# A change to a kernel

A Trainium2 kernel in Tile. Each change is traced through the code before it is run; then its result is given, and at the end why.

## The inputs

From the reference program:

~~~python
D_MODEL = 1024
BATCH = 1
SEQ = 512
DEPTH = 1
HEAD_DIM = 64
N_HEADS_NSA = 8
N_KV_NSA = 2
GROUP_NSA = N_HEADS_NSA // N_KV_NSA
N_HEADS_FOX = 8
MIX_WIDTH = (N_HEADS_NSA + N_HEADS_FOX) * HEAD_DIM
NSA_Q_W = N_HEADS_NSA * HEAD_DIM
NSA_KV_W = N_KV_NSA * HEAD_DIM
FOX_W = N_HEADS_FOX * HEAD_DIM
PROJ_SIZES = (NSA_Q_W, NSA_KV_W, NSA_KV_W, NSA_KV_W, NSA_KV_W, NSA_KV_W, NSA_KV_W,
              3 * N_HEADS_NSA, FOX_W, FOX_W, FOX_W, N_HEADS_FOX)
IN_WIDTH = sum(PROJ_SIZES)
D_FF = 2816
D_PLE = 256
ROPE_THETA = 500000.0
ROT_DIM = HEAD_DIM // 4
CMP_BLOCK = 32
CMP_STRIDE = 16
CMP_HIDDEN = 256
SEL_BLOCK = 64
SEL_TOPK = 16
WINDOW = 512
NSA_Q_BLOCK = 32
FOX_Q_BLOCK = 128
FORCED_SCORE = 1e6
EPS = 1e-6
NEG = -1e30
N_META = 16
HGRN_HEADS = 8
HGRN_EXPAND = 128
HGRN_FDIM = HGRN_HEADS * HGRN_EXPAND
HGRN_VDIM = D_MODEL
HGRN_HEAD_V = HGRN_VDIM // HGRN_HEADS
CONV_DIM = D_MODEL
CONV_WIDTH = 3
FFN_CONV_WIDTH = 3
CHUNK = 64
IN_TOTAL = sum(IN_SIZES)
def setup_inputs(seed=0):
    out = dict(first_inputs(seed))
    for name, value in second_inputs(seed + 1).items():
        if name != "x":
            out[name + "_2"] = value
    return out
def setup_inputs(seed=0):
    import zlib
    import numpy as np
    out = dict(_drawn_inputs(seed))
    spreads = {}
    factors = {'q_norm_nsa': 2.757,
     'k_norm_cmp': 3.819,
     'k_norm_slc': 5.796,
     'k_norm_win': 6.628,
     'cmp_pos_k': 8.0,
     'cmp_pos_v': 3.469,
     'ffn2_norm': 3.491,
     'ple_gate_norm': 6.872,
     'ple_norm': 2.844,
     'lb_param_2': 8.0,
     'attn_norm_w_2': 4.246,
     'hgrn_norm_w_2': 61.747,
     'ffn_norm_w_2': 26.692,
     'ffn_conv_b_2': 40.075,
     'final_norm_w_2': 7.79}
    for name, (base, spread) in spreads.items():
        noise = np.random.default_rng([zlib.crc32(name.encode()), seed]).standard_normal(out[name].shape)
        drawn = base * np.exp(spread * noise) if base else spread * noise
        out[name] = jnp.asarray(drawn.astype(out[name].dtype))
    for name, factor in factors.items():
        out[name] = (out[name] * factor).astype(out[name].dtype)
    return out
~~~

## The kernel

This version passes the check below. Parts that the changes do not touch are left out, as marked.

~~~python
from contextlib import ExitStack
import numpy as np
import concourse.bass as bass
import concourse.tile as tile
from concourse import mybir
FT = mybir.dt.float32
FR = mybir.dt.float32r
AF = mybir.ActivationFunctionType
OP = mybir.AluOpType
AX = mybir.AxisListType
SEQ, DM, DFF, META = 512, 1024, 2816, 16
T2 = SEQ + META
PRE = 4
CUT = META - PRE
TN = SEQ + PRE
TC = TN + 4
KB = DM // 128
FB = DFF // 128
HB = FB // 2
EPS = 1e-6
BIG = 1e30
LEVELS = (16, 8, 4, 2, 1)
NS, NZ, NPROB = 10, 3, 6
HALF_GROUPS = {"kk": (768, 1024), "qa0": (0, 128), "cc": (512, 640), "qa1": (256, 384), "vf0": (2328, 2456),
               "vf1": (2584, 2712), "kf0": (1816, 1944), "qf0": (1304, 1432), "kf1": (2072, 2200), "qf1": (1560, 1688)}
ATT_ORDER = ["cc", "kk", "qa0", "cmp_k", "qa1", "cmp_v", "kf0", "qf0", "kf1", "qf1", "vf0", "vf1"]
PCOLS = [("ffn1_norm", 8), ("mix_norm", 8), ("ffn2_norm", 8), ("ple_gate_norm", 8), ("ple_norm", 8),
# ... lines 28 to 32 left out
POFF = {}
# ... lines 34 to 37 left out
PW = _o
KCOLS = [("cos", 64), ("sin", 64), ("causal", 512), ("mcmp", 128), ("vcmp", 4), ("sel", 8)]
KOFF = {}
_o = 0
for _n, _w in KCOLS:
    KOFF[_n] = (_o, _w)
    _o += _w
KW = _o
class Clocks:
    ENGINES = ("PE", "DVE", "ACT", "POOL")
    HOP = {("ACT", "ACT"): 143.0, ("ACT", "DVE"): 142.0, ("ACT", "PE"): 270.0, ("DVE", "DVE"): 127.0, ("DVE", "ACT"): 128.0,
           ("DVE", "PE"): 250.0, ("PE", "ACT"): 197.0, ("PE", "DVE"): 196.0, ("PE", "PE"): 0.0}
    SETTLED = 250.0
    def __init__(self):
        self.free = dict.fromkeys(self.ENGINES, 0.0)
        self.hop = {e: np.array([self.HOP.get((f, e), 200.0) for f in self.ENGINES]) for e in self.ENGINES}
        self.marks, self.names, self.counts, self.index = {}, {}, {}, {}
        self.last = self.skip = 0.0
    def now(self):
        return max(self.free["PE"], self.skip)
    def spot(self, ap):
        t = ap.tensor
        step, parts = ap.ap[0]
        if t.name not in self.names:
            n = self.counts[t.tag] = self.counts.get(t.tag, -1) + 1
            self.names[t.name] = key = (t.tag, n % max(t.bufs or 1, 1))
            if key not in self.marks:
                self.marks[key] = np.full((2, len(self.ENGINES), 4, step), -1e9)
        start, o = divmod(ap.offset, step)
        dims = tuple(ap.ap[1:])
        if (o, dims) not in self.index:
            x = np.array([o])
            for s, c in dims:
                x = np.unique((x[:, None] + s * np.arange(c)).ravel())
            self.index[o, dims] = slice(x[0], x[-1] + 1) if len(x) == x[-1] - x[0] + 1 else x
        return self.marks[self.names[t.name]], slice(start // 32, (start + parts - 1) // 32 + 1), self.index[o, dims]
    def written(self, ap):
        m, q, x = self.spot(ap)
        return m[0, :, q, x].max() + self.SETTLED
    def issue(self, eng, cost, reads, writes):
        t = self.free[eng]
        e, hop = self.ENGINES.index(eng), self.hop[eng]
        reads, writes = [self.spot(a) for a in reads], [self.spot(a) for a in writes]
        for m, q, x in reads:
            t = max(t, (m[0][:, q, x].max(axis=(1, 2)) + hop).max())
        for m, q, x in writes:
            t = max(t, (m[:, :, q, x].max(axis=(0, 2, 3)) + hop).max())
        end = self.free[eng] = t + cost
        for k, spots in ((1, reads), (0, writes)):
            for m, q, x in spots:
                m[k, e, q, x] = end
        self.last = max(self.last, end)
def _free_size(ap):
    n = 1
    for c in ap.shape[1:]:
        n *= c
    return n
class Engine:
    def __init__(self, engine, name, clocks):
        self._engine, self._name, self._clocks = engine, name, clocks
    def __getattr__(self, fn):
        f = getattr(self._engine, fn)
        def call(*a, **k):
            r = f(*a, **k)
            if fn != "dma_start":
                self._note(fn, a, k)
            return r
        return call
    def _note(self, fn, a, k):
        if fn == "preload_act_table_set":
            self._clocks.issue(self._name, 1283.0, [], [])
            return
        args = list(a) + [v for n, v in k.items() if n not in ("out", "accum_out")]
        if "out" in k:
            args.insert(0, k["out"])
        aps = [x for x in args if isinstance(x, bass.AP)]
        outs, ins = aps[:1], aps[1:]
        n = max(_free_size(x) for x in aps[:2])
        scalars = sum(_free_size(x) == 1 for x in ins[1:])
        if "accum_out" in k:
            outs = outs + [k["accum_out"]]
        psum = [x.space == bass.MemoryType.PSUM for x in ins[:1] + outs[:1]]
        if self._name == "PE":
            n, m = _free_size(outs[0]), _free_size(ins[0])
            load = m / 1.2
            if fn == "transpose":
                cost = max(n / 1.2, load) + 2
            elif ins[0].dtype == FR:
                cost = max(n / 2.4, load) + 3
            else:
                cost = 2 * max(n / 1.2, load) + 4
        elif self._name == "ACT":
            cost = (51 if psum[0] else 93) + n * 0.833 + 93 * (scalars > 0 or "accum_out" in k)
        elif self._name == "DVE":
            if fn == "memset":
# ... lines 133 to 142 left out
class Slots:
    def __init__(self, clocks, n):
        self.clocks = clocks
        self.free = {i: 0.0 for i in range(n)}
    def ready(self, keep=0):
        now = self.clocks.now()
        return sum(t <= now for t in self.free.values()) > keep
    def get(self, keep=0, low=False):
        now = self.clocks.now()
        if not self.ready(keep):
            return None
        i = min(self.free, key=lambda j: (self.free[j] > now, j) if low else (self.free[j], j))
        del self.free[i]
        return i
    def give(self, i, when=None):
        assert i not in self.free
        self.free[i] = self.clocks.last if when is None else when
class Stream:
    def __init__(self, nc, vector, scalar, pool, specs, raw_bufs=4, ahead=2):
        self.nc, self.vector, self.scalar, self.pool, self.specs = nc, vector, scalar, pool, specs
        self.raw_bufs, self.ahead = raw_bufs, ahead
        self.raw, self.parts, self.kept = {}, {}, {}
        self.nd = self.ns = self.i = self.held = 0
    def load(self):
        ap, split = self.specs[self.nd]
        n = ap.shape[1]
        t = self.pool.tile([128, 1024], FT, name="wraw", tag="wraw", bufs=self.raw_bufs)
        self.nc.sync.dma_start(t[:, :n], ap)
        self.raw[self.nd] = t
        self.nd += 1
    def split(self):
        j = self.ns
        n = self.specs[j][0].shape[1]
        raw = self.raw[j]
        if self.specs[j][1]:
            if j in self.kept:
                hi, lo = (self.kept[j].tile([128, 1024], FR, name=x) for x in ("khi", "klo"))
            else:
                hi, lo = (self.pool.tile([128, 1024], FR, name=x, tag=x, bufs=self.ahead + 1) for x in ("whi", "wlo"))
            self.scalar.activation(hi[:, :n], raw[:, :n], AF.Copy)
            self.vector.tensor_sub(lo[:, :n], raw[:, :n], hi[:, :n].bitcast(FT))
            self.parts[j] = (hi, lo)
            del self.raw[j]
        self.ns += 1
    def keep(self, j, pool):
        self.kept[j] = pool
    def advance(self):
        while self.ns < min(self.i + self.ahead - self.held, len(self.specs)):
            while self.nd <= self.ns:
                self.load()
            self.split()
        low = min(self.raw) if self.raw else self.nd
        while self.nd < len(self.specs) and self.nd - low < self.raw_bufs:
            self.load()
    def get(self):
        while self.ns <= self.i:
            while self.nd <= self.ns:
                self.load()
            self.split()
        j = self.i
        self.i += 1
        if self.specs[j][1]:
            return self.parts.pop(j)
        return self.raw.pop(j)
def build(tc, A, out, dbg=None):
    nc = tc.nc
    M = Clocks()
    V, S, P, G = (Engine(e, n, M) for e, n in ((nc.vector, "DVE"), (nc.scalar, "ACT"), (nc.tensor, "PE"),
                                               (nc.gpsimd, "POOL")))
    ctx = ExitStack()
    base = ctx.enter_context(tc.tile_pool(name="base", bufs=1))
    wp = ctx.enter_context(tc.tile_pool(name="wp", bufs=1))
    ctx.enter_context(tc.manual_schedule())
    specs = []
    def add(ap, split=True):
        specs.append((ap, split))
    def add_down(w):
        def half(hf):
            for fb in range(KB):
                add(w[hf * KB + fb][:, :6 * 128])
                add(w[hf * KB + fb][:, 6 * 128:])
        return half
    def add_ffn(wg, wu, wd):
        half = add_down(wd)
        for hf in range(2):
            for f in range(HB):
                add(wg[hf * HB + f])
                add(wu[hf * HB + f])
            half(hf)
    add_ffn(A["ffn1_wg"], A["ffn1_wu"], A["ffn1_wd"])
    specs[0:1] = [(A["ffn1_wg"][0][:, c:c + 512], True) for c in (0, 512)]
    for a, b in ((0, 3), (3, 6), (6, 8)):
        add(A["w_aux"][:, a * 288:b * 288])
    for what in ATT_ORDER:
# ... lines 237 to 239 left out
        else:
            for c in range(2):
                add(A["w_half"][2 * list(HALF_GROUPS).index(what) + c])
    for half in range(2):
        for i in range(KB):
# ... lines 245 to 251 left out
    def in2_order(cb):
        if cb == 0:
            return "i q f g a gb c x b".split()
        return ("f q" if cb == KB - 1 else "q f").split() + "i g a gb c x b".split()
    for cb in range(KB):
        for name in in2_order(cb):
            add(A["w_in_2"][IN2.index(name) * KB + cb])
    first_out2 = len(specs)
    for i in range(KB):
        add(A["w_out_2"][i])
# ... lines 262 to 267 left out
    h = base.tile([128, KB, T2], FT, name="h")
    X0 = (base.tile([128, KB, T2], FR, name="x0h"), base.tile([128, KB, T2], FR, name="x0l"))
    X1 = (base.tile([128, KB, T2], FR, name="x1h"), base.tile([128, KB, T2], FR, name="x1l"))
    ssq = base.tile([128, T2], FT, name="ssq")
    rB = base.tile([128, T2], FT, name="rB")
    rtok = base.tile([128, 5], FT, name="rtok")
    par = base.tile([128, PW], FT, name="par")
    ident = base.tile([128, 128], FT, name="ident")
    ones = base.tile([128, 128], FT, name="ones")
    onesr = base.tile([128, 128], FR, name="onesr")
    def pc(name, j=0, rows=128):
        o, w = POFF[name]
        return par[:rows, o + j:o + j + 1]
    G.dma_start(ident, A["ident"])
    G.dma_start(h[:, :, :META], A["meta"].rearrange("p (k t) -> p k t", k=KB))
    V.memset(ones, 1.0)
    V.tensor_copy(onesr, ones)
    ws = Stream(nc, V, S, wp, specs)
    class Task:
        def __init__(self, gen, ready):
            self.gen, self.ready, self.cond = gen, ready, None
        def runnable(self, now):
            return self.ready <= now and (self.cond is None or self.cond())
        def advance(self):
            M.last = 0.0
            try:
                self.cond = next(self.gen)
                self.ready = M.last
            except StopIteration:
                tasks.remove(self)
    tasks, slots = [], []
    def spawn(gen, ready=0.0):
        tasks.append(Task(gen, ready))
    def service():
        moved = True
        while moved:
            moved = False
            for t in list(tasks):
                if t in tasks and t.runnable(M.now()):
                    t.advance()
                    moved = True
    def force():
# ... lines 310 to 312 left out
        times += [w + M.SETTLED for w in M.free.values() if w + M.SETTLED > now]
        if not times:
            def line(g):
                while g.gi_yieldfrom is not None and hasattr(g.gi_yieldfrom, "gi_frame"):
                    g = g.gi_yieldfrom
                return g.__name__, g.gi_frame.f_lineno
            raise RuntimeError(f"nothing left to wait for: {[(line(t.gen), t.ready) for t in tasks]} {now}")
        M.skip = min(times)
        service()
    def wait(cond):
        while not cond():
            service()
            if not cond():
                force()
    def drain():
        wait(lambda: not tasks)
    class Handle:
        def __init__(self, store, i, t):
            self.store, self.i, self.t = store, i, t
        def free(self):
            self.store.slots.give(self.i)
    class Store:
        def __init__(self, pool, name, n, shape, dt=FT):
            self.pools = pool if isinstance(pool, list) else [pool] * n
            self.name, self.shape, self.dt = name, shape, dt
            self.slots = Slots(M, n)
            slots.append(self.slots)
        def close(self):
            slots.remove(self.slots)
        def drop(self, ids):
            wait(lambda: all(i in self.slots.free for i in ids))
            for i in ids:
                del self.slots.free[i]
        def get(self, keep=0, low=False):
            i = self.slots.get(keep, low)
            if i is None:
                return None
            n = f"{self.name}{i}"
            return Handle(self, i, self.pools[i].tile(self.shape, self.dt, name=n, tag=n, bufs=1))
        def take(self, keep=0):
            while True:
                x = self.get(keep)
                if x is not None:
                    return x
                yield lambda: self.slots.ready(keep)
        def grab(self, low=False):
            wait(self.slots.ready)
            return self.get(0, low)
    sets = {"now": None}
    def table(want):
        if sets["now"] != want:
            S.preload_act_table_set(want)
            sets["now"] = want
    def act(o, i, fn, exact=False, **kw):
        want = {AF.Exp: "natural_log_exp_and_others", AF.Ln: "natural_log_exp_and_others",
                AF.Silu: "silu_and_others", AF.Sigmoid: "sigmoid_and_others"}.get(fn)
        if fn == AF.Ln and exact:
            want = "natural_log"
        if want:
            table(want)
        return S.activation(o, i, fn, **kw)
    def mm3(ps, w, x, first, last):
        (hi, lo), (x_hi, x_lo) = w, x
        for n, (a, b) in enumerate(((hi, x_hi), (hi, x_lo), (lo, x_hi))):
            for p, c in ps:
                P.matmul(p, a, b[:, c], start=first and n == 0, stop=last and n == 2)
    def wk(w, k, n=128):
        return w[0][:, k * n:(k + 1) * n], w[1][:, k * n:(k + 1) * n]
    def run(pieces, ev=None):
        for i, p in enumerate(pieces):
            p()
            if i == len(pieces) // 2:
                ws.advance()
            service()
        if ev is not None:
            spawn(ev, M.free["PE"])
            service()
    def pieces_of(ps, w, x, ks=range(KB), first=0, last=KB - 1, step=1, off=0):
        ks = list(ks)
        def xs(k):
            return x[k] if isinstance(x, list) else (x[0][:, k], x[1][:, k])
        def piece(part):
            def f():
                for k in part:
                    mm3(ps, wk(w, k - off), xs(k), k == first, k == last)
            return f
        return [piece(ks[i:i + step]) for i in range(0, len(ks), step)]
    def refine(r, v, t, wide=None):
        V.scalar_tensor_tensor(t, r, -0.5, r, op0=OP.mult, op1=OP.mult)
        V.tensor_mul(t, t, v)
        if wide is None:
            V.scalar_tensor_tensor(r, t, 1.5, r, op0=OP.add, op1=OP.mult)
        else:
            o, shape = wide
            V.scalar_tensor_tensor(o, t[..., None].to_broadcast(shape), 1.5, r[..., None].to_broadcast(shape),
                                   op0=OP.add, op1=OP.mult)
    def rsqrt(r, v, t, wide=None):
        yield
        act(r, v, AF.Ln)
        act(r, r, AF.Exp, scale=-0.5)
        yield
        refine(r, v, t, wide)
    class Norm:
        def __init__(self, gain, c0, n, x, pool):
            self.gain, self.c0, self.n, self.x, self.pool = gain, c0, n, x, pool
            self.count = 0
        def prep(self, kb):
            self.parts(kb)
            yield
            self.square(kb)
        def parts(self, kb):
            c = slice(self.c0, self.c0 + self.n)
            if self.x is not None:
                xh, xl = (t[:, kb, :self.n] for t in self.x)
                S.activation(xh, h[:, kb, c], AF.Copy, scale=pc(self.gain, kb))
                V.scalar_tensor_tensor(xl, h[:, kb, c], pc(self.gain, kb), xh.bitcast(FT), op0=OP.mult,
                                       op1=OP.subtract)
        def square(self, kb):
            c = slice(self.c0, self.c0 + self.n)
            if self.count == 0:
                S.activation(ssq[:, :self.n], h[:, kb, c], AF.Square)
            else:
                sq = self.pool.tile([128, T2], FT, name="sq", tag="sq", bufs=2)
                S.activation(sq[:, :self.n], h[:, kb, c], AF.Square)
                V.tensor_add(ssq[:, :self.n], ssq[:, :self.n], sq[:, :self.n])
            self.count += 1
        def factors(self, banks, pool):
            yield lambda: self.count == KB and M.written(ssq[:, :self.n]) <= M.now()
            yield from wide_factors(ssq, self.n, rB, banks, pool)
        def token_factors(self, banks, **k):
            yield lambda: self.count == KB and M.written(ssq[:, :self.n]) <= M.now()
            yield from row_factors(ssq, self.n, rtok, banks, **k)
    def tok_blocks(n):
        if n == SEQ:
            return [(j, j * 128, 128) for j in range(4)]
        return [(4, 0, META)] + [(j, META + j * 128, 128) for j in range(4)]
    def wide_factors(src, n, dst, banks, pool):
        hi = pool.tile([128, T2], FR, name="nhi")[:, :n]
        lo = pool.tile([128, T2], FR, name="nlo")[:, :n]
        v = pool.tile([128, T2], FT, name="nwv")[:, :n]
        t = pool.tile([128, T2], FT, name="nwt")[:, :n]
        dst = dst[:, :n]
        S.activation(hi, src[:, :n], AF.Copy)
        yield
        V.tensor_sub(lo, src[:, :n], hi.bitcast(FT))
        yield
        for c in ([slice(0, n)] if n <= 512 else [slice(0, n // 2), slice(n // 2, n)]):
            b = yield from banks.take()
            d = b.t[:, :c.stop - c.start]
            for i, x in enumerate((hi, lo)):
                P.matmul(d, onesr, x[:, c], start=i == 0, stop=i == 1)
            yield
# ... lines 465 to 467 left out
    def row_factors(src, n, r, banks, dst=None, keep_v=None):
# ... lines 469 to 474 left out
        v = base.tile([128, 8], FT, name="nv", tag="nv", bufs=2)
        t = base.tile([128, 8], FT, name="nt", tag="nt", bufs=2)
        v, t, r = v[:, :nj], t[:, :nj], r[:, :nj]
        V.tensor_scalar(v, ps[:, :nj], 1.0 / DM, EPS, op0=OP.mult, op1=OP.add)
        if keep_v is not None:
            V.tensor_scalar(keep_v, v, EPS, None, op0=OP.mult)
        b.free()
# ... lines 482 to 493 left out
    def down_proj(hid, evac, accs):
        for fb in range(KB):
            b = accs.grab()
            ps = [(b.t, c512)]
            run(pieces_of(ps, ws.get(), hid, range(0, 6), 0, HB - 1))
            run(pieces_of(ps, ws.get(), hid, range(6, HB), 0, HB - 1, off=6), evac(fb, b))
    def ffn(norm, next_norm, pool, extra=None):
        n = SEQ
        hh = pool.tile([128, HB, n], FR, name="hh")
        hl = pool.tile([128, HB, n], FR, name="hl")
        def glu(f, g_, u_):
            yield lambda: state["rB"]
            g = pool.tile([128, n], FT, name="g", bufs=2)
            u = pool.tile([128, n], FT, name="u", bufs=2)
# ... lines 508 to 519 left out
        def evac(hf):
            def one(fb, b):
                hs = h[:, fb, META:]
                V.scalar_tensor_tensor(hs, b.t, 0.5, hs, op0=OP.mult, op1=OP.add)
                b.free()
                if hf:
                    yield
                    yield from next_norm.prep(fb)
                yield
            return one
        state = {"rB": False}
        def factors():
            yield from norm.factors(banks, pool)
            state["rB"] = True
        def up(b):
            if ws.i < 2:
                run(pieces_of([(b.t, c512)], ws.get(), norm.x, range(4)))
                return pieces_of([(b.t, c512)], ws.get(), norm.x, range(4, 8), off=4)
            return pieces_of([(b.t, c512)], ws.get(), norm.x)
        spawn(factors())
        for hf in range(2):
            for f in range(HB):
# ... lines 542 to 544 left out
                run(up(u_), glu(f, g_, u_))
                if extra is not None and hf == 0 and f == 5:
                    extra()
            down_proj((hh, hl), evac(hf), banks)
    c512 = slice(0, SEQ)
    PS = bass.MemoryType.PSUM
    ps_a, ps_b = ctx.enter_context(ExitStack()), ctx.enter_context(ExitStack())
    pa_ = ps_a.enter_context(tc.tile_pool(name="psa", bufs=1, space=PS, side="right"))
    pb_ = ps_b.enter_context(tc.tile_pool(name="psb", bufs=1, space=PS, side="left"))
    banks = Store([pa_] * 4 + [pb_] * 4, "b", 8, [128, 512])
    with tc.tile_pool(name="ffn1", bufs=1) as pool:
# ... lines 556 to 563 left out
        for kb in range(KB):
            n0.parts(kb)
            if kb in (0, 1, 4):
                ws.split()
# ... lines 568 to 573 left out
    with tc.tile_pool(name="att", bufs=1) as pool:
        kc = pool.tile([128, KW], FT, name="kconst")
        G.dma_start(kc, A["kconst"])
        def kk(name):
            o, w = KOFF[name]
            return kc[:, o:o + w]
        selr = pool.tile([40, 8], FR, name="selr")
        CC = pool.tile([40, SEQ], FR, name="CC")
        VF = pool.tile([128, 4, 8, 65], FT, name="VF")
        VS = pool.tile([128, 4, 4, 65], FT, name="VS")
        GF = pool.tile([128, 4, 32], FT, name="GF")
        G3 = pool.tile([128, 4, 24], FT, name="G3")
        G0V = pool.tile([128, 4, 8], FT, name="G0V")
        OA = pool.tile([128, 4, 512], FT, name="OA")
        OB = pool.tile([128, 4, 512], FT, name="OB")
        cols = pool.tile([128, 4], FT, name="cols")
        tabs = pool.tile([128, 3, 2, 4, 16], FT, name="tabs")
        e2 = pool.tile([128, 4], FT, name="e2")
        KC = pool.tile([128, 2, 2, 32], FR, name="KC")
        VBD = pool.tile([64, 2, 128], FT, name="VBD")
        w2 = pool.tile([128, 2, 2, 64], FT, name="w2")
# ... lines 595 to 609 left out
        def seen(*aps):
            return lambda: all(M.written(a) <= M.now() for a in aps)
# ... lines 612 to 657 left out
        def proj_aux():
            bs = [banks.grab() for _ in range(4)]
            k = 0
            for nk in (3, 3, 2):
                w = ws.get()
                def piece(k, i, w=w):
                    def f():
                        hi, lo = wk(w, i, 288)
                        for t in range(4):
                            c = slice(t * 128, (t + 1) * 128)
                            for n, (a, b) in enumerate(((X0[0], hi), (X0[0], lo), (X0[1], hi))):
                                P.matmul(bs[t].t[:, :288], a[:, k, c], b, start=k == 0 and n == 0,
                                         stop=k == KB - 1 and n == 2)
                    return f
# ... lines 672 to 689 left out
        def ev_vf(bs, half):
            yield lambda: done["rB"]
            for t in range(4):
                src = bs[t // 2].t[:, (t % 2) * 256:(t % 2) * 256 + 256].rearrange("p (a d) -> p a d", a=4)
                S.activation(VF[:, t, 4 * half:4 * half + 4, 0:64], src, AF.Copy, scale=rtok[:, t:t + 1])
                if t % 2:
                    bs[t // 2].free()
                yield
            done["vf", half] = True
        def proj_half(ev):
            bs = [banks.grab() for _ in range(2)]
            for wi in range(2):
                w = ws.get()
                def piece(k, i, w=w):
                    def f():
                        hi, lo = wk(w, i, 256)
                        for t in range(4):
                            c = slice(t * 128, (t + 1) * 128)
                            d = bs[t // 2].t[:, (t % 2) * 256:(t % 2) * 256 + 256]
                            for n, (a, b) in enumerate(((X0[0], hi), (X0[0], lo), (X0[1], hi))):
                                P.matmul(d, a[:, k, c], b, start=k == 0 and n == 0 and t % 2 == 0,
                                         stop=k == KB - 1 and n == 2, skip_group_check=True)
                    return f
                run([piece(4 * wi + i, i) for i in range(4)], ev(bs) if wi else None)
        def halves(a):
            return slice(64 * a, 64 * a + 64), slice(64 - 64 * a, 128 - 64 * a)
        def stack(n, keep=0):
            while not stacks.ready(n + keep - 1):
                yield lambda: stacks.ready(n + keep - 1)
            r = [stacks.get() for _ in range(n)]
            return [(i, stack_tiles[i]) for i in r]
        def split_q(z, col, r):
            for a in range(2):
                me, ot = halves(a)
                S.activation(r[a][1][me], z[me], AF.Copy, scale=col[me])
            yield
            for a in range(2):
                me, ot = halves(a)
                V.scalar_tensor_tensor(r[a][1][ot], z[me], col[me], r[a][1][me].bitcast(FT), op0=OP.mult, op1=OP.subtract)
            yield
        def split_k(z, col, r):
            for a in range(2):
                me, ot = halves(a)
                S.activation(r[2 * a][1][me], z[me], AF.Copy, scale=col[me])
            yield
            for a in range(2):
                me, ot = halves(a)
                kh, kl = r[2 * a][1], r[2 * a + 1][1]
                V.scalar_tensor_tensor(kl[me], z[me], col[me], kh[me].bitcast(FT), op0=OP.mult, op1=OP.subtract)
                S.activation(kh[ot], kh[me].bitcast(FT), AF.Copy)
            yield
        def double_k(r, out):
            for a in range(2):
                me, ot = halves(a)
                (i, kh), (j, kl) = r[2 * a:2 * a + 2]
                S.activation(kl[ot], kl[me].bitcast(FT), AF.Copy)
                out.append(((i, j), (kh, kl)))
            yield
        def rotate(z, cos, sin, nh):
            tmp = pool.tile([128, 4, 4, 16], FT, name="rtmp")
            for a in (0, 8):
                V.tensor_tensor(tmp[:, :, :nh, a:a + 8], z[:, :, :, 8 - a:16 - a],
                                sin[:, :, None, a:a + 8].to_broadcast([128, 4, nh, 8]), op=OP.mult)
            z16 = z[:, :, :, 0:16]
            V.tensor_tensor(z16, z16, cos[:, :, None, :].to_broadcast([128, 4, nh, 16]), op=OP.mult)
            V.tensor_add(z16, z16, tmp[:, :, :nh])
        def turn_pair(hz, p, b):
            z = hz.t.rearrange("p (t c) -> p t c", t=4)
            for t in range(4):
                P.transpose(b.t[:, t * 128:t * 128 + 128], z[:, t, p * 128:p * 128 + 128], ident)
        def qk_half(hz, tables, pairs):
            def g(bs):
# ... lines 762 to 764 left out
                vru = pool.tile([128, 3, 4, 4], FT, name="vru", bufs=4)
# ... lines 766 to 770 left out
                for i in range(2):
                    t2 = slice(2 * i, 2 * i + 2)
                    V.tensor_tensor(z[:, t2], bs[i].t.rearrange("p (t h d) -> p t h d", t=2, h=4),
                                    r[:, t2, :, None].to_broadcast([128, 2, 4, 64]), op=OP.mult)
# ... lines 775 to 782 left out
        def pair(hz, p, left, kind, j, col):
# ... lines 784 to 794 left out
            left[0] -= 1
            if not left[0]:
                hz.free()
            yield
# ... lines 799 to 833 left out
        def starter():
            while True:
                yield lambda: queue and flying["n"] < NPROB and sc.slots.ready(2)
                flying["n"] += 1
                spawn(unit(queue.pop(0), sc.get()))
        def unit(u, hp):
# ... lines 840 to 846 left out
            P.matmul(s.t[:, :n], lq, k[1][:, :n], start=False, stop=extra is None)
            if extra is not None:
                P.matmul(s.t[:, :n], selr[:, extra:extra + 1].to_broadcast([40, 128]), CC[:, :n],
                         start=False, stop=True)
# ... lines 851 to 853 left out
            mn = pool.tile([128, 1], FT, name="mn", bufs=8)
# ... lines 855 to 875 left out
            rc = pool.tile([128, 1], FT, name="rc", bufs=8)
# ... lines 877 to 881 left out
        def user(ids, n):
            uses.setdefault(ids, 0)
            if n:
                uses[ids] += n
            def f():
                uses[ids] -= 1
                if not uses[ids]:
                    for i in ids:
                        stacks.give(i)
            return f
        foxq = [0] * 4
        def fox_after(qt):
            foxq[qt] += 1
            if foxq[qt] == 8:
                spawn(out_norm(OB, "out_norm_fox", qt, normed))
        def fox_units(j, qs):
            fr = [(user((qs[a][0],), 4), user(ks["f", j][a][0], 4)) for a in range(2)]
            for qt in (3, 2, 1, 0):
                for a in range(2):
                    hd = 2 * j + a
                    def fin(o, rc, qt=qt, hd=hd):
                        S.activation(OB[:, qt, hd * 64:hd * 64 + 64], o[:, :64], AF.Copy, scale=rc)
                    queue.append(dict(q=qs[a][1], k=ks["f", j][a][1], qt=qt, head=hd, free=fr[a], fin=fin,
                                      after=lambda qt=qt: fox_after(qt), v=lambda kb, hd=hd: VF[:, kb, hd, :], ready=lambda: done["vf", j // 2]))
        nsaq = [0] * 4
        def nsa_after(qt):
            nsaq[qt] += 1
            if nsaq[qt] == 20:
                done["nsa"] += 1
# ... lines 911 to 920 left out
                        def fin(o, rc, qt=qt, hd=hd, kind=kind):
                            V.tensor_mul(rc, rc, G3[:, qt, hd * 3 + 1 + kind:hd * 3 + 2 + kind])
                            d = OA[:, qt, hd * 64:hd * 64 + 64]
                            V.scalar_tensor_tensor(d, o[:, :64], rc, d, op0=OP.mult, op1=OP.add)
# ... lines 925 to 929 left out
        def fox_queue(j, r):
            yield lambda: nsa["n"] == 4 and done["aux"]
            fox_units(j, r)
        def nsa_queue():
            for j in range(4):
                yield lambda: j in qn and ("n", 0) in ks and ("n", 1) in ks and done["aux"]
                nsa_units(j)
                nsa["n"] += 1
        def cmp_sink(which, z):
# ... lines 939 to 941 left out
            for kv in range(2):
                for a in range(2):
                    src = z[64 * kv:64 * kv + 64]
                    src = bass.AP(tensor=src.tensor, offset=src.offset + a, ap=[src.ap[0], [2, 16], [16, 31]])
                    pos = par[64 * kv:64 * kv + 64, o + a * 16:o + a * 16 + 16]
                    V.tensor_tensor(t[64 * a:64 * a + 64, :, kv * 32:kv * 32 + 31], src,
# ... lines 948 to 950 left out
        def cmp_hidden(which, out_gen):
# ... lines 952 to 954 left out
            def ev():
                hd = pool.tile([128, 2, 2, 64], FT, name=f"cmph{which}")
# ... lines 957 to 969 left out
                def piece(jb, c=c, w=w):
                    def f():
                        for r in range(4 * c, 4 * c + 4):
                            o = (r % 4) * 256 + jb * 128
                            P.matmul(bs[jb].t[:, :64], w[:, o:o + 128], t[:, r, :], start=r == 0, stop=r == 15)
                    return f
                run([piece(0), piece(1)], ev() if c == 3 else None)
        def cmp_out(hd, which, po):
            for jb in range(2):
                P.matmul(po[:64, :64], hd[:, jb], w2[:, which, jb], start=jb == 0, stop=jb == 1)
        def cmp_k_gen(hd):
# ... lines 981 to 983 left out
            z = pool.tile([64, 64], FT, name="ckz")
            sq = pool.tile([64, 64], FT, name="cks")
            ss = pool.tile([64, 4], FT, name="ckr")
# ... lines 987 to 995 left out
            kz = pool.tile([64, 2, 32], FT, name="ckt")
# ... lines 997 to 1006 left out
        def cmp_v_gen(hd):
            b = yield from banks.take(1)
            cmp_out(hd, 1, b.t)
            yield
            for kv in range(2):
                for a in range(2):
                    V.tensor_copy(VBD[32 * a:32 * a + 32, kv, 64 * a:64 * a + 64], b.t[32 * kv:32 * kv + 32, :64])
            b.free()
            done["cv"] = True
        def cmp_attend(j):
# ... lines 1017 to 1025 left out
            e = pool.tile([128, 4, 2, 32], FT, name="ce", bufs=2)
            m8 = pool.tile([128, 4, 2], FT, name="cm", bufs=2)
            r8 = pool.tile([128, 4, 2], FT, name="cr", bufs=2)
# ... lines 1029 to 1062 left out
        def cmp_all():
            yield lambda: done["ck"] and done["cv"] and done["aux"]
            for j in range(4):
                yield lambda: j in qfree
                yield from cmp_attend(j)
        def out_norm(o, gain, t, dest):
            hz = yield from sc.take()
            ss = pool.tile([128, 4], FT, name="oss", bufs=4)
# ... lines 1071 to 1087 left out
            yield
            c = slice(t * 128, t * 128 + 128)
            S.activation(dest[0][:, :, c], z, AF.Copy)
            yield
# ... lines 1092 to 1096 left out
        def nsa_norm(t):
            yield lambda: nsaq[t] == 20
            yield from out_norm(OA, "out_norm_nsa", t, na)
        def ev_out(fb, b, norm=None):
            hs = h[:, fb, META:]
            V.tensor_add(hs, b.t, hs)
            b.free()
            yield
            if norm is not None:
                yield from norm.prep(fb)
        def mix_factors():
            yield from nmix.token_factors(banks, keep_v=e2)
            done["rB"] = True
# ... lines 1110 to 1134 left out
        done["proj"] = True
        wait(lambda: len(na[2]) == 4)
        for fb in range(KB):
            b = banks.grab()
            run(pieces_of([(b.t, c512)], ws.get(), X0, range(4), 0, 3), ev_out(fb, b))
        half = []
        for fb in range(2):
            wait(lambda: {2, 3} <= normed[2])
            half.append((banks.grab(), ws.get()))
            ws.held = fb
            run(pieces_of([(half[fb][0].t[:, 256:], slice(256, 512))], half[fb][1], X0, range(4, 8), 4, 7, off=4))
        wait(lambda: len(normed[2]) == 4)
        tasks[:] = [t for t in tasks if t.gen.__name__ != "starter"]
        drain()
# ... lines 1149 to 1153 left out
    ppool = pp.enter_context(tc.tile_pool(name="pp", bufs=1))
    ph = ppool.tile([128, 2, SEQ], FR, name="ph")
    pl = ppool.tile([128, 2, SEQ], FR, name="pl")
    pr = ppool.tile([128, 2, SEQ], FT, name="pr")
    G.dma_start(pr, A["p"].rearrange("p (k t) -> p k t", k=2))
    with tc.tile_pool(name="ffn2", bufs=1) as pool:
        n2 = Norm("ffn2_norm", META, SEQ, X1, pool)
        nple = Norm("ple_gate_norm", META, SEQ, X0, pool)
        for fb in range(KB):
            if fb < 2:
                b, w = half[fb]
                run(pieces_of([(b.t[:, :256], slice(0, 256))], w, X0, range(4, 8), 4, 7, off=4), ev_out(fb, b, n2))
                ws.held = 0
                continue
# ... lines 1168 to 1173 left out
    with tc.tile_pool(name="ple", bufs=1) as pool:
        eT = pool.tile([128, KB, SEQ], FT, name="eT")
        ess = pool.tile([128, SEQ], FT, name="ess")
        rE = pool.tile([128, SEQ], FT, name="rE")
        nat = Norm("attn_norm_w_2", 0, T2, X1, pool)
        done = {"e": 0, "scaled": 0, "rB": False}
        def ev_e(fb, b):
            S.activation(eT[:, fb], b.t, AF.Copy)
            sq = pool.tile([128, SEQ], FT, name="sqe", bufs=2)
            S.activation(ess if fb == 0 else sq, b.t, AF.Square)
            b.free()
            yield
            if fb:
                V.tensor_add(ess, ess, sq)
            done["e"] += 1
        def ev_gate(fb, b):
            yield lambda: done["rB"]
            z = pool.tile([128, SEQ], FT, name="z", bufs=3)
# ... lines 1192 to 1201 left out
        def e_factors():
            yield lambda: done["e"] == KB
            yield lambda: M.written(ess) <= M.now()
            yield from wide_factors(ess, SEQ, rE, banks, pool)
            for fb in range(KB):
                yield
                e = eT[:, fb]
                V.scalar_tensor_tensor(e, e, pc("ple_norm", fb), rE, op0=OP.mult, op1=OP.mult)
                done["scaled"] += 1
        def gate_factors():
            yield from nple.factors(banks, pool)
            done["rB"] = True
        spawn(gate_factors())
        spawn(e_factors())
        for c in range(2):
            w = ws.get()
            for f in range(4):
                b = banks.grab()
                def piece(b=b, f=f, w=w):
                    for k in range(2):
                        hi, lo = wk(w, k, 512)
                        fs = slice(f * 128, f * 128 + 128)
                        mm3([(b.t, c512)], (hi[:, fs], lo[:, fs]), (ph[:, k], pl[:, k]), k == 0, k == 1)
                run([piece], ev_e(c * 4 + f, b))
        for fb in range(KB):
# ... lines 1227 to 1235 left out
    def pv2(ps, n):
        return ps[:, :, :n // 2]
    def r2(t):
        return t.rearrange("p (a n) -> p a n", a=2)
    def proj2(ps, n, end, w, x, *a):
        m = n // 2
        if not isinstance(ps, list):
            ps = [ps[:, i] for i in range(2)]
        return pieces_of([(ps[i][:, :m], slice(end - n + i * m, end - n + i * m + m)) for i in range(2)], w, x, *a)
    ps_c = ctx.enter_context(tc.tile_pool(name="psc", bufs=1, space=PS, side="left"))
    accs = Store(ps_c, "acc", 2, [128, 2, 512])
    with tc.tile_pool(name="hgrn", bufs=1) as pool:
        mh, ml = X0
        kc = pool.tile([128, 192 + T2], FT, name="k2")
        G.dma_start(kc, A["kconst2"])
        mD, reset = kc[:, :192].rearrange("p (l t) -> p l t", l=6), kc[:, 192:]
        lb = pool.tile([128, 8], FT, name="lb")
        lb1 = pool.tile([128, 8], FT, name="lb1")
        rB2 = pool.tile([128, TC], FT, name="rB2")
        ATs = []
        for i in range(2):
            t = pool.tile([128, 4, 128], FT, name=f"AT{i}")
            G.memset(t, 0.0)
            ATs.append(t)
        CX = []
        for i in range(2):
            CX.append(pool.tile([128, TC], FT, name=f"CX{i}"))
# ... lines 1263 to 1271 left out
        def start2():
# ... lines 1273 to 1278 left out
            t0 = pool.tile([128, 8], FT, name="lbt0")
            t1 = pool.tile([128, 8], FT, name="lbt1")
# ... lines 1281 to 1291 left out
        WIDTH = {"f": T2, "i": T2, "c": TC, "x": TC}
        def ev_scale(st, name, fn=None):
            def g(b):
# ... lines 1295 to 1302 left out
                yield
                if fn is not None:
                    act(x.t, x.t, fn)
                    yield
                st[name] = x
            return g
        def ev_v(st):
            def g(b):
                x = yield from stores["i"].take()
                S.activation(r2(x.t), pv2(b.t, T2), AF.Copy)
                b.free()
                yield
                st["i"] = x
            return g
        def ev_c(st):
            def g(b):
                z = CX[st["cb"] % 2]
                V.tensor_mul(r2(z), pv2(b.t, TC), r2(rB2))
                b.free()
                st["c"] = z
                yield
            return g
# ... lines 1325 to 1340 left out
            def g(b):
                x = yield from stores["yb"].take()
                t = x.t
                V.tensor_mul(r2(t), pv2(b.t, TN), r2(rB[:, CUT:]))
                b.free()
                yield lambda: "conv" in st and "gated" in st
                V.tensor_mul(t, t, st["conv"].t)
                V.tensor_mul(t, t, st["gb"].t)
                st["conv"].free()
                st["gb"].free()
                st["yb"] = x
                yield
            return g
        def ev_gates(st):
            def g(b):
# ... lines 1356 to 1359 left out
                last = st["cb"] == KB - 1
                if not last:
                    act(st["f"].t, st["f"].t, AF.Sigmoid)
                act(st["a"].t, st["a"].t, AF.Sigmoid)
                yield
                act(x.t, x.t, AF.Sigmoid)
                if not last:
                    act(st["q"].t, st["q"].t, AF.Silu)
                act(st["g"].t, st["g"].t, AF.Silu)
                if not last:
                    spawn(hgrn(st))
                yield
# ... lines 1372 to 1376 left out
        MAIN = slice(META, T2)
        def blocks(t, hs):
            a = t if hs <= 8 else t[:, MAIN]
            return a.rearrange("p (b two s) -> p b two s", two=2, s=hs)
        def ctile(t, c):
            return t[:, META + 128 * c:META + 128 * (c + 1)]
        def hgrn(st):
# ... lines 1384 to 1420 left out
            def diag(li, lhs, rhs):
                for c in range(4):
                    d = pd[c // 2].t[:, (c % 2) * 192 + li * 32:(c % 2) * 192 + li * 32 + 32]
                    for b in range(4):
                        o = META + 128 * c + 32 * b
                        if li:
                            P.matmul(d[32 * b:32 * b + 32], lhs[:, o:o + 32], rhs[:, o:o + 32], start=True, stop=True)
                        else:
                            P.matmul(d[32 * b:32 * b + 16, 16:], lhs[:, o:o + 16], rhs[:, o + 16:o + 32],
                                     start=True, stop=True)
                if li:
                    P.matmul(md[:, li - 1], lhs[:, :META], rhs[:, CUT:META], start=True, stop=True)
            def level(hs):
                hx = yield from stores["X"].take()
                x = hx.t
                xb, gb, kb_, qb = (blocks(a, hs) for a in (x, gc, k, q))
                ref = gb[:, :, 0, hs - 1:hs].to_broadcast([128, xb.shape[1], hs])
                V.tensor_tensor(xb[:, :, 0], ref, gb[:, :, 0], op=OP.subtract)
                V.tensor_tensor(xb[:, :, 1], gb[:, :, 1], ref, op=OP.subtract)
# ... lines 1440 to 1470 left out
            rd = pool.tile([128, 4, 32], FT, name="rd")
            tmm = pool.tile([META, 5, PRE], FT, name="tmm")
            am = pool.tile([META, PRE], FT, name="am")
# ... lines 1474 to 1479 left out
            for i in range(2):
                tm = pool.tile([128, 2, 5, 32], FT, name="tm")
# ... lines 1482 to 1514 left out
            nv = pool.tile([128, 3, 8], FT, name="hnv", bufs=2)
# ... lines 1516 to 1528 left out
            om_ = pool.tile([PRE, 128], FT, name="om", bufs=2)
# ... lines 1530 to 1598 left out
        def part(groups, end, x, a, b):
            for bs, w, n, ev in groups:
                run(proj2(bs[0].t if len(bs) == 1 else [x_.t for x_ in bs], n, end, w, x, range(a, b), 0, 7),
                    ev(*bs) if b == KB else None)
# ... lines 1603 to 1623 left out
        def ev_out2(fb, *bs):
            hs = r2(h[:, fb, CUT:])
            if len(bs) == 1:
                V.tensor_add(hs, pv2(bs[0].t, TN), hs)
            else:
                for i, b in enumerate(bs):
                    V.tensor_add(hs[:, i], b.t[:, :TN // 2], hs[:, i])
            for b in bs:
                b.free()
            yield
            yield from nf.prep(fb)
# ... lines 1635 to 1644 left out
        ws.held = 1
# ... lines 1646 to 1648 left out
        ws.held = 0
# ... lines 1650 to 1660 left out
    ps_d = ctx.enter_context(tc.tile_pool(name="psd", bufs=1, space=PS, side="right"))
    accs = Store(ps_c, "acc", 2, [128, 2, 512])
    banks = Store(ps_d, "h", 4, [128, 512])
    with tc.tile_pool(name="ffn3", bufs=1) as pool:
        hh = pool.tile([128, HB, SEQ], FR, name="hh")
        hl = pool.tile([128, HB, SEQ], FR, name="hl")
        PA = [pool.tile([128, TN], FT, name=f"PA{i}") for i in range(2)]
        done = {"rB": False, "last": False}
        def act3(f, ff, pa, pb):
# ... lines 1670 to 1673 left out
            t = pool.tile([128, SEQ], FT, name="t3", bufs=2)
            u = pool.tile([128, SEQ], FT, name="u3", bufs=2)
# ... lines 1676 to 1690 left out
        last = pool.tile([128, SEQ], FT, name="last")
        def final():
# ... lines 1693 to 1695 left out
            v, r, t = (pool.tile([128, 4], FT, name=n_) for n_ in ("fv", "fr", "ft"))
# ... lines 1697 to 1717 left out
            def one(fb, b):
                hs = h[:, fb, META:]
                V.tensor_add(hs, b.t, hs)
                b.free()
                yield
                if hf and fb < KB - 1:
                    nfin.square(fb)
                elif hf:
                    S.activation(last, h[:, fb, META:], AF.Square)
                    yield
                    done["last"] = True
            return one
        def factors3():
            yield from nf.factors(banks, pool)
            done["rB"] = True
# ... lines 1733 to 1744 left out
def _cols(v):
    v = np.asarray(v).reshape(-1)
    return v.reshape(-1, 128).T
def _fm(w):
    k, f = w.shape
    return np.ascontiguousarray(w.reshape(k // 128, 128, f // 128, 128).transpose(2, 1, 0, 3)).reshape(f // 128, 128, k)
def _down(w):
    a = w.reshape(2, HB, 128, KB, 128).transpose(0, 3, 2, 1, 4)
    return np.ascontiguousarray(a).reshape(2 * KB, 128, HB * 128)
def layout(I):
    g = {k: np.asarray(v) for k, v in I.items()}
    A = {}
# ... lines 1757 to 1780 left out
    parts = []
    for n, wd in PCOLS:
# ... lines 1783 to 1785 left out
        elif n == "rot_gains":
            a = np.concatenate([g[m].reshape(64)[:16] for m in ("q_norm_nsa", "k_norm_slc", "k_norm_win")])
            parts.append(np.tile(a[None, :], (128, 1)))
# ... lines 1789 to 1821 left out
    md = np.tile(md, (4, 1, 1)).reshape(128, -1)
# ... lines 1823 to 1826 left out
def kernel(**inputs):
# ... lines 1828 to 1831 left out
    A = {n[3:]: nc.dram_tensor(n, a.shape, mybir.dt.from_np(a.dtype), kind="ExternalInput").ap()
         for n, a in arrays.items()}
    out = nc.dram_tensor("out", (128, KB * SEQ), FT, kind="ExternalOutput").ap()
# ... lines 1835 to 1840 left out
~~~

## The check

Each version is built for the chip and then run in the instruction-level simulator with its race detector on. The run must end, and the outputs must be finite and agree with the reference within bounds. A version can fail by a data race, a semaphore race, a deadlock, NaN or inf, wrong values, a read of memory that it has not written, or a refusal by the build. The simulator fills memory that was never written with NaN and refuses most reads of bytes that still belong to an earlier tile. Tile gives a tile its slot at its first write; tiles of one tag take their slots in the order in which the code first writes them, while other ready work may be reordered; a deadlock over slots is found when the kernel is built.

## Change 1, to the kernel above

~~~diff
--- before.py
+++ after.py
@@ -55,14 +55,17 @@
         self.last = self.skip = 0.0
     def now(self):
         return max(self.free["PE"], self.skip)
+    def turn(self, ap, bufs):
+        t = ap.tensor
+        n = self.counts[t.tag] = self.counts.get(t.tag, -1) + 1
+        self.names[t.name] = t.tag, n % bufs
+        return ap
     def spot(self, ap):
         t = ap.tensor
         step, parts = ap.ap[0]
-        if t.name not in self.names:
-            n = self.counts[t.tag] = self.counts.get(t.tag, -1) + 1
-            self.names[t.name] = key = (t.tag, n % max(t.bufs or 1, 1))
-            if key not in self.marks:
-                self.marks[key] = np.full((2, len(self.ENGINES), 4, step), -1e9)
+        key = self.names.get(t.name, t.name)
+        if key not in self.marks:
+            self.marks[key] = np.full((2, len(self.ENGINES), 4, step), -1e9)
         start, o = divmod(ap.offset, step)
         dims = tuple(ap.ap[1:])
         if (o, dims) not in self.index:
@@ -70,7 +73,7 @@
             for s, c in dims:
                 x = np.unique((x[:, None] + s * np.arange(c)).ravel())
             self.index[o, dims] = slice(x[0], x[-1] + 1) if len(x) == x[-1] - x[0] + 1 else x
-        return self.marks[self.names[t.name]], slice(start // 32, (start + parts - 1) // 32 + 1), self.index[o, dims]
+        return self.marks[key], slice(start // 32, (start + parts - 1) // 32 + 1), self.index[o, dims]
     def written(self, ap):
         m, q, x = self.spot(ap)
         return m[0, :, q, x].max() + self.SETTLED
@@ -158,8 +161,8 @@
         assert i not in self.free
         self.free[i] = self.clocks.last if when is None else when
 class Stream:
-    def __init__(self, nc, vector, scalar, pool, specs, raw_bufs=4, ahead=2):
-        self.nc, self.vector, self.scalar, self.pool, self.specs = nc, vector, scalar, pool, specs
+    def __init__(self, nc, clocks, vector, scalar, pool, specs, raw_bufs=4, ahead=2):
+        self.nc, self.clocks, self.vector, self.scalar, self.pool, self.specs = nc, clocks, vector, scalar, pool, specs
         self.raw_bufs, self.ahead = raw_bufs, ahead
         self.raw, self.parts, self.kept = {}, {}, {}
         self.nd = self.ns = self.i = self.held = 0
@@ -178,7 +181,9 @@
             if j in self.kept:
                 hi, lo = (self.kept[j].tile([128, 1024], FR, name=x) for x in ("khi", "klo"))
             else:
-                hi, lo = (self.pool.tile([128, 1024], FR, name=x, tag=x, bufs=self.ahead + 1) for x in ("whi", "wlo"))
+                b = self.ahead + 1
+                hi, lo = (self.clocks.turn(self.pool.tile([128, 1024], FR, name=x, tag=x, bufs=b), b)
+                          for x in ("whi", "wlo"))
             self.scalar.activation(hi[:, :n], raw[:, :n], AF.Copy)
             self.vector.tensor_sub(lo[:, :n], raw[:, :n], hi[:, :n].bitcast(FT))
             self.parts[j] = (hi, lo)
@@ -282,7 +287,7 @@
     G.dma_start(h[:, :, :META], A["meta"].rearrange("p (k t) -> p k t", k=KB))
     V.memset(ones, 1.0)
     V.tensor_copy(onesr, ones)
-    ws = Stream(nc, V, S, wp, specs)
+    ws = Stream(nc, M, V, S, wp, specs)
     class Task:
         def __init__(self, gen, ready):
             self.gen, self.ready, self.cond = gen, ready, None
@@ -348,7 +353,7 @@
             if i is None:
                 return None
             n = f"{self.name}{i}"
-            return Handle(self, i, self.pools[i].tile(self.shape, self.dt, name=n, tag=n, bufs=1))
+            return Handle(self, i, M.turn(self.pools[i].tile(self.shape, self.dt, name=n, tag=n, bufs=1), 1))
         def take(self, keep=0):
             while True:
                 x = self.get(keep)
~~~

### Trace

1. The diff, hunk by hunk.
- Hunk 1 adds `Clocks.turn(ap, bufs)`, which sets `names[t.name] = (t.tag, n % bufs)`. `spot` now takes `key = self.names.get(t.name, t.name)` and no longer assigns keys by tag at first sight. It touches `counts`, `names` and `marks`, and no engine instruction.
- Hunk 2: `spot` returns `self.marks[key]`.
- Hunk 3: `Stream.__init__` gains the parameter `clocks`.
- Hunk 4: the tiles of tags `whi` and `wlo` ([128, 1024] FR, `bufs` 3) pass through `turn`.
- Hunk 5: `Stream(nc, M, V, S, wp, specs)`.
- Hunk 6: every `Store` tile (PSUM `b0`..`b7`, `acc0`, `acc1`, `h0`..`h3`, and SBUF stores) passes through `turn(..., 1)`.

2. Does the new Python run? `turn` reads `ap.tensor` on the value that `pool.tile` returns. `h = base.tile(...)` is sliced directly, and `V.memset(ones, 1.0)` hands a bare tile to `_note`, which keeps `isinstance(x, bass.AP)` arguments and takes `max` over `aps[:2]`. An empty list would raise there, so a bare tile is an AP. The old `spot` read `.tensor`, `.tag` and `.name` on those same objects, so the attributes exist. The argument order `nc, clocks, vector, scalar, pool, specs` matches `nc, M, V, S, wp, specs`. `self.names[t.name] = t.tag, n % bufs` is a tuple. The generator in `split` is unpacked at once with `b = 3`. No exception arises from these lines.

3. Are keys of turned tiles what they were? Splits j = 0, 1, 2, 3 give `("whi", 0)`, `("whi", 1)`, `("whi", 2)`, `("whi", 0)`, and split 100 of that tag gives slot 1. Before, the number came at the first access, `self.scalar.activation(hi[:, :n], ...)`, which follows creation immediately. The order is the same. Store tiles get `("b3", 0)` every time, as `n % max(1, 1)` gave before. One condition applies: `t.name` must differ per tile. The old `if t.name not in self.names` rotation depended on that as well. If names repeated, `turn` would overwrite the entry and three slots would share one changing key, which alters estimates only.

4. Can a `marks` array be too small? It is sized by `step` at the first use of a key. For turned tiles one tag has one shape per store name: `acc` is [128, 2, 512] in both `Store` calls. For unturned tiles the key is now the tile's own name. With unique names each array fits its own tile, and the same name with a different shape (`kc` as "kconst" and "k2", `hh` at HB×512 in every FFN) does not collide in the printed lines. The cost is host memory: 2·4·4·1024·8 B = 256 KiB per `wraw` tile, some tens of MiB over a few hundred loads, which the build can carry.

5. What changes in behaviour? Unturned rotating tiles (`wraw`, `sq`, `g`, `u`, `mn`, `rc`, `vru`, `oss`, `ce`, `cm`, `cr`, `nv`, `nt`, `z`, `sqe`, `t3`, `u3`, `hnv`, `om`) start with marks of −1e9. `issue` no longer delays their first write behind the readers of the slot's previous tile. Example: the third `sq` (`bufs=2`) was modelled as waiting for the `V.tensor_add` on the first, and is now modelled as free. `M.free`, `M.last` and `Task.ready` come out earlier, so `service()` advances tasks at other points between PE pieces. The instruction set stays the same and the traced order moves.

6. Can a new trace order read data before its writer is traced? The gates on data are Python flags set after tracing: `self.count == KB`, `done["rB"]`, `state["rB"]`, `done["vf", j // 2]`, `"conv" in st`, `nsaq[t] == 20`, `len(normed[2]) == 4`. `M.written(...) <= M.now()` is added on top of `self.count == KB` and only postpones. For `seen(*aps)` the mark of an unwritten tile was −1e9 on a fresh key before, or a stale earlier time on a reused slot, so it never proved that a write had been traced. Its uses lie in lines left out. In the printed lines many readers follow their writer by a flag or by program order inside one generator; others, such as `down_proj` on `hh` and `hl`, have no flag and follow it by the modelled times.

7. Can a PSUM bank be reused while live? `Slots.get` deletes slot i from `free`, and only `give` returns it. In `evac.one` the `b.free()` follows the `V.scalar_tensor_tensor(hs, b.t, ...)` read, and in `ev_vf` `bs[t // 2].free()` follows both activations (t = 1 frees bank 0, t = 3 bank 1). Times decide which free bank is chosen, never whether a held one is. The new tile of tag `b{i}` with `bufs=1` is ordered by Tile behind the traced readers of the old one. In `proj_half` the flag `start=k == 0 and n == 0 and t % 2 == 0` stays on the first matmul of a bank that the handle owns alone, so the written-bits logic does not depend on the bank number.

8. Can a rotating tag hold more live tiles than `bufs`, giving a slot deadlock under `manual_schedule`?
- `sq`: write and last read sit in one `square` call with no `yield`, so at most one is open in trace order.
- `mn`: `bufs=8` against `flying["n"] < NPROB` = 6, a counted bound.
- `whi`, `wlo`, `wraw`: driven by `ws.i`, `ns`, `nd`, `held`, none of which reads a clock.
- `sqe` (`bufs=2`): written, then `yield`, then read. A third `ev_e` writing before the first reads would be needed. `service()` walks `list(tasks)` in spawn order, and the older task's `ready` is the end of its ACT work. A task two later is spawned with a later `M.free["PE"]`, and its PE pieces are short (6 matmuls), so this is the tightest printed case. Its ACT costs are unchanged and the dropped slot wait only makes `ready` earlier, so older tasks finish sooner in the model than before.
- `g`, `u`, `z`, `vru`, `oss`, `t3`, `u3`, `hnv`: the deciding lines are in `glu`, `ev_gate`, `qk_half`, `out_norm`, `act3` and the left-out parts, and are not guessed at.

9. Can `force()` raise "nothing left to wait for"? It advances `M.skip` to the next task, slot or engine time plus `SETTLED`. `written` returns a mark plus `SETTLED`, and a mark never exceeds `M.free` of its engine, so such a condition is met by skipping. The first lines of `force` are left out.

10. Numerics. A reordering may change the order of `ssq` additions and of the `OA` accumulations in `fin`, which moves fp32 rounding only. Activation table loads follow `table(want)` in trace order on ACT, so each `act` still gets its set. No `dma_start`, wait, pool size or operand is added or removed, so space and legality are untouched.

11. Weighing. No fault follows from the printed lines. The change alters a cost model that steers trace order, and correctness rests on flags, on `Slots`, on Tile's dependencies and, as for `hh` and `hl` in `down_proj`, on the modelled times. The riskiest effect is a shifted order overrunning a rotating tag held across a `yield`, such as `sqe`, `g` or `oss`, which could show as a slot deadlock at build. For PSUM reuse the closing line is `del self.free[i]` with `b.free()` after the last read, and for `mn` it is `flying["n"] < NPROB`. The forecast is a pass, with a deadlock as the lesser possibility.

Verdict before the run: it passes the check (chance of passing: 80 in 100).

### Result

The version passed the check.

## Why change 1 passed

A near version read memory that it had not written, or went out of bounds:

~~~text
RuntimeError: Attempt to read data for sbuf tensor whi_106 (id: 21) accessed memory that's partially uninitialized
~~~

From that version to this one:

~~~diff
--- before.py
+++ after.py
@@ -182,6 +182,6 @@
                 hi, lo = (self.kept[j].tile([128, 1024], FR, name=x) for x in ("khi", "klo"))
             else:
-                n = self.ahead + 1
-                hi, lo = (self.clocks.turn(self.pool.tile([128, 1024], FR, name=x, tag=x, bufs=n), n)
+                b = self.ahead + 1
+                hi, lo = (self.clocks.turn(self.pool.tile([128, 1024], FR, name=x, tag=x, bufs=b), b)
                           for x in ("whi", "wlo"))
             self.scalar.activation(hi[:, :n], raw[:, :n], AF.Copy)
~~~

The new cost model only steers trace order and the choice among free slots. The place where the edit could most easily break data is `Stream.split`, where `n = self.specs[j][0].shape[1]` is the width both loaded (`t[:, :n]` in `load`) and written into `hi` and `lo`. This version puts the slot count in a fresh name, `b = self.ahead + 1`, so `self.scalar.activation(hi[:, :n], raw[:, :n], AF.Copy)` and the `tensor_sub` into `lo[:, :n]` still cover the full width.

The near version wrote `n = self.ahead + 1` instead. With `ahead=2` that makes `n` equal to 3, so only columns 0 to 2 of each `whi` and `wlo` tile are written. The first spec has 512 columns, and `wk(w, 0)` hands `hi[:, 0:128]` to the first matmul of `mm3`: 125 of those 128 columns were never written. The message names `whi_106` as "partially uninitialized"; it names no instruction, so that matmul is the likely reader, `hi` being used before `lo`.

The rule comes from the message: every byte that a matmul reads must first be written under that tile. The code supplies the widths. On a chip the near version would multiply by stale SBUF contents (not run). The pass is a simulator result only.

The trace in hindsight. The forecast was right. Steps 2, 3 and 5 decided it: the new lines run with `b = 3`, turned keys are unchanged, and what moves is trace order and the choice among free slots. The trace never tested that `n` survives the new assignment, the risk the near version shows.

Step 8 stands on `whi`, `wlo` and `wraw`: the `Stream` counters read no clock. Step 5 is false for `wraw`: its write is a `dma_start` on `nc.sync`, which no `Engine` wraps, so `issue` never delayed that write and nothing changes for the tag. Step 5 also overstates in "The instruction set stays the same": `table(want)` emits a table load whenever the wanted set differs from the last one traced, so a new order can change the number of loads. Neither point bears on the verdict.

Steps 6, 8 and 9 rested on left-out lines (`seen` uses, `glu`, `ev_gate`, `force`); step 3 assumed unique tile names. The result settles the doubts on a slot deadlock at `sqe`, `g`, `oss` and on `force()` raising.

To carry over. When an edit adds a local assignment inside a function that slices tiles, check that the new name does not rebind a width used by later slices, and compare the columns written with the columns the matmuls read.
